# A change to a kernel

A Trainium2 kernel in raw Bass. Each change is traced through the code before it is run; then its result is given, and at the end why.

## The inputs

From the reference program:

~~~python
D_MODEL = 1024
BATCH = 1
SEQ = 256
DEPTH = 2
CHUNK = 64
Q_BLOCK = 128
ROPE_THETA = 500000.0
NORM_EPS = 1e-6
ROPE_FRACTION_DEN = 4
DSA_HEADS = 4
DSA_HEAD_DIM = 64
DSA_IDX_HEADS = 8
DSA_IDX_DIM = 64
DSA_TOPK_MAX = 256
DSA_IDX_SCALE = (DSA_IDX_HEADS * DSA_IDX_DIM) ** -0.5
DIFF_HEADS = 4
DIFF_QK_DIM = 32
DIFF_V_DIM = 2 * DIFF_QK_DIM
MLA_HEADS = 8
MLA_Q_LORA = 256
MLA_KV_LORA = 128
MLA_NOPE_DIM = 64
MLA_ROPE_DIM = 32
MLA_V_DIM = 64
D_MIX = DSA_HEADS * DSA_HEAD_DIM + DIFF_HEADS * DIFF_V_DIM + MLA_HEADS * MLA_V_DIM
IN_SPLITS = (
    DSA_HEADS * DSA_HEAD_DIM,
    DSA_HEAD_DIM,
    DSA_HEAD_DIM,
    DSA_IDX_HEADS * DSA_IDX_DIM,
    DSA_IDX_DIM,
    DSA_IDX_HEADS,
    DIFF_HEADS * 2 * DIFF_QK_DIM,
    DIFF_HEADS * 2 * DIFF_QK_DIM,
    DIFF_HEADS * DIFF_V_DIM,
    MLA_Q_LORA,
    MLA_KV_LORA,
    MLA_ROPE_DIM,
)
N_IN = sum(IN_SPLITS)
D_FF = 3584
MOE_EXPERTS = 8
MOE_TOP_K = 2
MOE_D_FF = 3584
N_DENSE = (DEPTH + 1) // 2
~~~

The reference program's inputs, by name, type and shape:

~~~text
x: float32 [1, 256, 1024]
positions: int32 [1, 256]
attn_norm: float32 [2, 1024]
w_in: float32 [2, 1024, 2152]
mla_q_norm: float32 [2, 256]
w_uq: float32 [2, 256, 768]
mla_kv_norm: float32 [2, 128]
w_ukv: float32 [2, 128, 1024]
diff_lambda_q1: float32 [2, 32]
diff_lambda_k1: float32 [2, 32]
diff_lambda_q2: float32 [2, 32]
diff_lambda_k2: float32 [2, 32]
diff_subln: float32 [2, 64]
w_out: float32 [2, 1024, 1024]
ffn_norm: float32 [2, 1024]
dense_w_gate: float32 [1, 1024, 3584]
dense_w_up: float32 [1, 1024, 3584]
dense_w_down: float32 [1, 3584, 1024]
moe_router: float32 [1, 1024, 8]
moe_w_gate: float32 [1, 8, 1024, 3584]
moe_w_up: float32 [1, 8, 1024, 3584]
moe_w_down: float32 [1, 8, 3584, 1024]
final_norm: float32 [1024]
~~~

## The kernel

This version passes the check below. Parts that the changes do not touch are left out, as marked.

~~~python
import math
from contextlib import ExitStack
import concourse.bass as bass
from concourse import mybir
from concourse.alu_op_type import AluOpType as ALU
F32 = mybir.dt.float32
F32R = mybir.dt.float32r
BF16 = mybir.dt.bfloat16
I32 = mybir.dt.int32
ACT = mybir.ActivationFunctionType
AX = mybir.AxisListType
P = 128
CHUNK = 64
# ... lines 14 to 19 left out
MASKED = -(2.0 ** 100)
TAKEN = -3.0e38
RING = 3
SLOT = 4096
ARENA = 15808
FFN_ARENA = 7168
ROWS_ROOM = 4864
PARTS = 7
EXTRA_AT = 896 + 1536 + 1536 + 1600 + 1024 + 1024 + 768 + 256 + 1024
WBANKS = 4
LISTS = ("""
X.0.0 SP.0 FL.0 SP.1 FL.1 X.0.1 FL.2 FL.3 SP.2 SP.3 X.1.0 X.1.1 N1.0 FL.4 FL.5 SP.4 SP.5 SP.6 SP.7 C1.0 AN PC.0 N1.1
SP.8 SP.9 C2.0 PC.1 SP.10 TR R.i.0 R.i.1 PI.1 SP.11 PI.0 CT.0 SP.12 PK.0 PK.1 SP.13 C1.1 QC.0.1 SP.14 R.kr.0 SP.15
SP.16 IT.0 SP.17 KIT.0 SP.18 QC.0.0 PA.1 IT.1 KIT.1 MR R.c.0 C2.1 U.idx.0.0 KV.0.1 KV.0.0 U.idx.0.1 U.idx.1.0 R.a.1
U.idx.1.1 U.idx.1.2 R.a.0 R.kr.1 U.idx.0.2 CT.1 U.idx.0.3 U.idx.1.3 PA.0 TK.1.0 MK.0.0 MK.0.1 MQ.0.0 KV.1.1 TK.0.0
R.c.1 AT.1 MQ.0.1 QC.1.1 TK.0.1 U.mla.0.3 TK.0.2 TK.0.3 KV.1.0 TK.0.4 QC.1.0 TK.1.1 TK.0.5 CB.mla.0.3 SP.19 U.mla.0.2
TP.mla.0.3 R.b.0 TK.1.2 CB.mla.0.2 U.mla.0.0 TK.0.6 PB.0 MQ.1.0 MK.1.0 MQ.1.1 MK.1.1 O.mla.0.3 TK.1.3 CB.mla.0.0 SP.20
TP.mla.0.0 AT.0 TP.mla.0.2 U.mla.1.2 U.mla.1.1 TK.1.4 U.mla.1.0 TK.0.7 O.mla.0.2 TK.1.5 SP.21 BT.0 CB.mla.1.1
CB.mla.1.0 PB.1 CB.mla.1.2 TP.mla.1.2 U.diff.0.2 TK.1.6 O.mla.0.0 TP.mla.1.1 U.diff.0.3 CB.diff.0.2 O.mla.1.2
TP.mla.1.0 U.mla.0.1 CB.diff.0.3 O.mla.1.1 TP.diff.0.2 TK.1.7 BT.1 U.diff.0.1 O.mla.1.0 TP.diff.0.3 U.dsa.0.1
O.diff.0.2 R.b.1 CB.dsa.0.1 FL.6 FL.7 TP.mla.0.1 FL.8 O.diff.0.3 TP.diff.0.1 CB.mla.0.1 CB.diff.0.1 U.diff.0.0
U.diff.1.2 O.mla.0.1 TP.dsa.0.1 O.diff.0.1 CB.diff.0.0 U.dsa.0.0 TP.diff.0.0 CB.diff.1.2 U.diff.1.0 O.dsa.0.1
TP.diff.1.2 U.diff.1.1 CB.diff.1.0 O.diff.0.0 TP.dsa.0.0 U.mla.1.3 CB.dsa.0.0 O.diff.1.2 TP.diff.1.0 CB.diff.1.1
U.dsa.1.0 O.dsa.0.0 TP.diff.1.1 U.dsa.1.1 FL.9 O.diff.1.0 CB.dsa.1.0 TP.mla.1.3 FL.10 CB.mla.1.3 D1.0 U.diff.1.3 D2.0
CB.diff.1.3 O.diff.1.1 TP.dsa.1.0 O.mla.1.3 CB.dsa.1.1 OT.0.1 TP.dsa.1.1 OT.0.0 O.dsa.1.0 TP.diff.1.3 SP.22 O.dsa.1.1
D1.1 SP.23 D2.1 O.diff.1.3 SP.24 SP.25 SP.26 SP.27 WO.0.0 OT.1.0 OT.1.1 WO.0.1 NF1.0 XF.0.0 WO.1.0 SP.28 SP.29 SP.30
WO.1.1 XF.0.1 FL.11 NF1.1 FL.12 FL.13 FL.14 FL.15
""", """
N1.0 X.0.0 X.0.1 SP.0 SP.1 N1.1 FL.0 R.kr.0 SP.2 SP.3 X.1.0 PC.0 R.kr.1 X.1.1 SP.4 SP.5 SP.6 SP.7 C1.0 FL.1 SP.8 PC.1
SP.9 C2.0 PI.1 SP.10 SP.11 PI.0 SP.12 PK.0 SP.13 SP.14 R.i.0 PK.1 SP.15 R.i.1 CT.0 SP.16 PA.1 C1.1 QC.0.0 IT.1 MR IT.0
R.c.0 C2.1 KIT.0 KV.0.1 SP.17 KIT.1 KV.0.0 U.idx.0.0 QC.0.1 U.idx.0.1 U.idx.1.0 U.idx.1.1 U.idx.1.2 CT.1 R.a.0
U.idx.1.3 R.c.1 U.idx.0.2 U.idx.0.3 PA.0 MQ.0.1 TK.1.0 MK.0.0 MK.0.1 SP.18 MQ.0.0 KV.1.1 TK.0.0 QC.1.1 TK.0.1 SP.19
TK.0.2 QC.1.0 TK.1.1 TK.0.3 U.mla.0.3 KV.1.0 CB.mla.0.3 U.mla.0.1 TK.0.4 TK.0.5 PB.0 TP.mla.0.3 CB.mla.0.1 U.mla.0.2
MK.1.1 TP.mla.0.1 MK.1.0 MQ.1.0 MQ.1.1 TK.1.2 U.mla.0.0 TK.1.3 R.b.0 O.mla.0.1 O.mla.0.3 BT.0 U.mla.1.3 TK.1.4
CB.mla.0.2 TK.1.5 SP.20 TP.mla.0.0 SP.21 TP.mla.0.2 CB.mla.0.0 AT.0 R.b.1 U.mla.1.0 U.diff.0.3 PB.1 O.mla.0.2
CB.diff.0.3 O.mla.0.0 CB.mla.1.3 TP.mla.1.0 TP.mla.1.3 U.diff.0.2 U.mla.1.2 CB.diff.0.2 CB.mla.1.0 O.mla.1.3
TP.diff.0.3 U.diff.0.0 R.a.1 O.mla.1.0 TK.0.6 BT.1 TP.diff.0.2 U.mla.1.1 CB.diff.0.0 O.diff.0.3 FL.2 TK.0.7 CB.mla.1.2
TP.mla.1.2 U.diff.0.1 TK.1.6 O.diff.0.2 CB.mla.1.1 TP.diff.0.0 U.diff.1.1 CB.diff.0.1 FL.3 O.mla.1.2 TP.mla.1.1
U.dsa.0.1 CB.diff.1.1 O.diff.0.0 TP.diff.0.1 U.diff.1.0 FL.4 O.mla.1.1 TK.1.7 FL.5 TP.diff.1.1 FL.6 AT.1 O.diff.0.1
CB.diff.1.0 U.dsa.0.0 CB.dsa.0.1 TP.dsa.0.1 O.diff.1.1 TP.diff.1.0 CB.dsa.0.0 U.dsa.1.0 U.dsa.1.1 FL.7 O.dsa.0.1
O.diff.1.0 D1.0 TP.dsa.0.0 U.diff.1.2 FL.8 TP.dsa.1.0 U.diff.1.3 O.dsa.0.0 TP.dsa.1.1 FL.9 D2.0 FL.10 CB.diff.1.2
CB.dsa.1.0 O.dsa.1.0 CB.diff.1.3 CB.dsa.1.1 OT.0.1 OT.0.0 TP.diff.1.2 SP.22 O.dsa.1.1 LR SP.23 SP.24 O.diff.1.2 SP.25
TP.diff.1.3 SP.26 WO.0.0 D1.1 O.diff.1.3 SP.27 D2.1 WO.0.1 OT.1.0 OT.1.1 XF.0.0 NF1.0 NF2.0 FL.11 HS.0.0 XF.0.1 HS.0.1
SP.28 SP.29 FL.12 WO.1.0 SP.30 WO.1.1 XF.1.0 RT.0 XF.1.1 FL.13 NF1.1 FL.14 PL.0 NF2.1 RT.1 HS.1.0 FL.15 GR.0.0 PL.1
HS.1.1 GR.0.1 GR.1.0 GR.1.1
""")
def attention_items(layer):
    words = [word.split(".") for word in LISTS[layer].split()]
    order = [(name, *[int(w) if w.isdigit() else w for w in rest]) for name, *rest in words]
    units = [item[1:] for item in order if item[0] == "U"]
    order = [(item[0], units.index(item[1:])) if item[0] in ("U", "CB", "TP", "O") else item for item in order]
    return order, units
def hybrid_block(nc, a, out):
    x = a["x"]
    S, D = x.shape[1], x.shape[2]
    DEPTH, _, NIN = a["w_in"].shape
    T, KT = S // P, D // P
    HA, DA = 4, 64
    HI, DI = 8, 64
    TOPK = min(256, S // 4)
    LAM_INIT = [0.8 - 0.6 * math.exp(-0.3 * layer) for layer in range(DEPTH)]
    IDX_SCALE = (HI * DI) ** -0.5
# ... lines 82 to 85 left out
    NF = DR // 2
# ... lines 87 to 93 left out
    PROJ = {"PC": (c_q, end), "PI": (q_i, k_i), "PK": (k_i, k_b), "PA": (q_a, q_i), "PB": (k_b, c_q)}
    LOADS = ("PC", "PI", "PK", "UP", "PA", "PB", "WO0", "WO1")
    IDXP = HI // 2
    ORDER, UNITS = zip(*[attention_items(layer) for layer in range(DEPTH)])
    NU = len(UNITS[0])
    INDEX = [[n for n in range(NU) if UNITS[layer][n][0] == "idx"] for layer in range(DEPTH)]
    NI = len(INDEX[0])
    OPENED = [("N1", 0), ("X", 0, 0), ("X", 0, 1), ("SP", 0), ("SP", 1), ("SP", 2)]
    NOT_JOBS = ("U", "R", "CB", "N1", "N2", "C1", "C2", "D1", "D2", "NF1", "NF2", "SP", "TK", "AN", "LR", "HS", "FL", "GR", "TR", "MR")
    JOB, FILL = {}, {}
    for layer in range(DEPTH):
        for item in ORDER[layer]:
            if item[0] == "FL":
# ... lines 107 to 116 left out
    for layer in range(DEPTH):
# ... lines 118 to 133 left out
    with ctx:
        def sb(name, shape, dt=F32):
            return ctx.enter_context(nc.sbuf_tensor(name, shape, dt))
# ... lines 137 to 140 left out
        with nc.sbuf_tensor("arena", [P, ARENA], F32) as arena:
            pass
        with nc.sbuf_tensor("ffn_arena", [P, FFN_ARENA], F32) as ffn_arena:
            split = [nc.sbuf_tensor(name, [P, T, 4, P], F32R) for name in ("hidT_hi", "hidT_lo")]
            split += [nc.sbuf_tensor(name, [P, D], F32R) for name in ("y_hi", "y_lo")]
            split.append(nc.sbuf_tensor("selT", [P, T, P], F32R))
            split += [nc.sbuf_tensor(name, [P, KT, S], F32R) for name in ("xU_hi", "xU_lo")]
# ... lines 148 to 150 left out
        with nc.sbuf_tensor("ahead_of_rows", [P, ROWS_ROOM], F32):
            rows = [nc.sbuf_tensor("hn_hi0", [P, D], F32R), nc.sbuf_tensor("sel", [P, T, 2 * P], F32R),
                    nc.sbuf_tensor("rowsel", [P, T, P], F32R), nc.sbuf_tensor("ident_share", [P, T, P + 2], F32R),
                    nc.sbuf_tensor("share_parts", [P, E, T, 2], F32R)]
            with rows[0] as hn_hi0, rows[1] as sel, rows[2] as rowsel, rows[3] as ident_share, rows[4] as share_parts:
                pass
        with nc.sbuf_tensor("ahead_of_hn_hi1", [P, D], F32):
            with nc.sbuf_tensor("hn_hi1", [P, D], F32R) as hn_hi1:
                pass
        with nc.sbuf_tensor("ahead_of_extra", [P, EXTRA_AT], F32):
# ... lines 161 to 164 left out
        def sem(name):
            return ctx.enter_context(nc.semaphore(name))
# ... lines 167 to 169 left out
        with nc.sbuf_tensor("hn_low", [P, T, D], F32R) as hn_low:
# ... lines 171 to 177 left out
        neg_chunk = sb("neg_chunk", [P, CHUNK])
        mask_k = sb("mask_k", [P, 2 * CHUNK], BF16)
        cgain, sgain = layer_gains[:, 0:CQ + CKV], layer_gains[:, CQ + CKV:]
        sin = sb("sin", [P, T, NF])
        stat = sb("stat", [P, 2 * (2 * DEPTH + 1), 2])
        halves_room = sb("halves_room", [P, 8])
        mhalf, half_scale = halves_room[:, 0:4], halves_room[:, 4:6]
# ... lines 185 to 189 left out
        top8 = sb("top8", [P, 8])
        wi = sb("wi", [P, T, HI])
# ... lines 192 to 220 left out
        prob = carve(3 * 2 * S).rearrange("p (b m s) -> p b m s", b=3, m=2)
        score_all = carve(T * S)
        score = score_all.rearrange("p (t s) -> p t s", t=T)
# ... lines 224 to 246 left out
        before = carve(P)
# ... lines 248 to 271 left out
        pair = [ctx.enter_context(nc.psum_tensor(f"pair{i}", [P, 2, 512], F32)) for i in range(2)]
# ... lines 273 to 294 left out
        consts_ready = sem("consts_ready")
        pool_chain = sem("pool_chain")
        dve_chain = sem("dve_chain")
# ... lines 298 to 312 left out
        logits_ready = sem("logits_ready")
        relu_done = sem("relu_done")
        index_added = sem("index_added")
# ... lines 316 to 392 left out
        def part_free(eng, part, shift=0):
            for layer in range(DEPTH):
                i = (part - LAYER_PART[layer]) // 4
                if 0 <= i < len(SPLIT_SLOTS):
                    name = SPLIT_SLOTS[i]
                    keys = [(layer, name, t) if name in PROJ else (layer, "WO", t, int(name[2])) for t in range(T)]
                    eng.wait_ge(job_done, max(JOB[key] for key in keys) + 1)
                    return
            eng.wait_ge(part_used, shift + used_up(part))
        TURNED = {key: i for i, key in enumerate(key for key in JOB if len(key) > 1 and (
            key[1] in ("X", "OT") or key[0:2] == (0, "XF")))}
# ... lines 404 to 415 left out
        def places(half, e, last):
            found = []
            for i, j in enumerate([*range(3, NCH + 1), 1, 2]):
# ... lines 419 to 422 left out
                found.append((j, e + (1 if j > 2 else 2), step, part, 0 if last else e * FFN_PARTS,
                              not (last and j == NCH), not last))
            return found
# ... lines 426 to 429 left out
        def bc(ap, shape):
            for _ in range(len(shape) - len(ap.shape)):
                ap = ap.unsqueeze(1)
            return ap.to_broadcast(shape)
        def keys(t):
            return P * (t + 1)
        ATTENDING = [[n for n in range(NU) if n not in INDEX[layer]] for layer in range(DEPTH)]
        LATER = [ORDER[0], [item for item in ORDER[1] if item not in OPENED]]
        NE = len(ATTENDING[0])
        def exp_count(layer, n):
# ... lines 440 to 445 stand in the diff
        LAST = [{unit[0:2]: n for n, unit in enumerate(UNITS[layer])} for layer in range(DEPTH)]
        def last_output(layer, t, diff=False):
            return [item[1] for item in ORDER[layer] if item[0] == "O" and UNITS[layer][item[1]][1] == t
                    and diff == (UNITS[layer][item[1]][0] == "diff")][-1]
        INVERTED = {key: i + 1 for i, key in enumerate((layer, item[1]) for layer in range(DEPTH) for item in ORDER[layer]
                                                       if item[0] == "CB" and UNITS[layer][item[1]][0] != "diff")}
        ROPES = [[item for item in ORDER[layer] if item[0] == "R"] for layer in range(DEPTH)]
        def roped_by(eng, layer, key):
            eng.wait_ge(roped, layer * len(ROPES[0]) + ROPES[layer].index(("R", *key)) + 1)
        NORMS = [("attn", 0), ("ffn", 0), ("attn", 1), ("ffn", 1), ("final", 1)]
        def norm_count(which, t):
            return NORMS.index(which) * T + t + 1
        def weighted_count(which, t, i=1):
            return 2 * T * (NORMS.index(which) - 1) + (2 * t + i + 1 if which != ("ffn", 1) else t + 1)
# ... lines 460 to 462 left out
        for layer in range(DEPTH):
            for i, c in enumerate(SPLIT_SLOTS):
                FREE[USE[(layer, c)]] = (lo_done, LAYER_PART[layer] + 4 * i + 4)
            FREE[USE[(layer, "UP")]] = (job_done, 1 + max(n for key, n in JOB.items() if key[:2] in ((layer, "QC"), (layer, "KV"))))
# ... lines 467 to 470 left out
        def _(sp):
# ... lines 472 to 565 left out
        def _(pool):
            chained = [0]
            def link(ins):
                chained[0] += 1
                ins.then_inc(pool_chain, 1)
                pool.wait_ge(pool_chain, chained[0])
# ... lines 572 to 580 left out
            pool.memset(neg_chunk[0:CHUNK, :], MASKED).then_inc(consts_ready, 1)
            pool.wait_ge(consts_ready, 1)
# ... lines 583 to 616 left out
            def rotated(ins):
                rotations[0] += 1
                ins.then_inc(roped, 1)
                pool.wait_ge(roped, rotations[0])
            def attention(layer):
                for item in ORDER[layer]:
# ... lines 623 to 668 left out
                    elif name == "NF1":
                        norm_root(("ffn", layer), t)
                        if (layer, t) == (1, 0):
# ... lines 672 to 679 left out
                            pool.iota(slots, [[P, 2], [1, P]], base=0, channel_multiplier=0,
                                      allow_small_or_imprecise_dtypes=True).then_inc(consts_ready, 1)
# ... lines 682 to 705 left out
        def _(pe):
# ... lines 707 to 749 left out
            def transpose_rows(layer, item):
# ... lines 751 to 758 left out
                else:
                    pe.wait_ge(normed, weighted_count(("attn" if name == "X" else "ffn", layer), t, i))
                transposes(b, cols(h if (layer, name) == (0, "X") else hn, t, 4 * i, 4)).then_inc(job_done, 1)
            def transpose_residual(item):
                _, t, i = item
# ... lines 764 to 766 left out
            def logits(layer, n):
                kind, t, p = UNITS[layer][n]
                S2 = logit_bank[n % 4]
                nk = keys(t)
                if n >= 4:
                    if n - 4 in INDEX[layer]:
                        pe.wait_ge(relu_done, index_count(layer, n - 4))
# ... lines 774 to 797 left out
            def attention(layer):
                for item in LATER[layer]:
# ... lines 800 to 804 left out
                    elif name in PROJ:
                        t, n = item[1], width(name)
                        b = begin(key)
                        split_product(LAYER_PART[layer] + 4 * SPLIT_SLOTS.index(name), t, b, n,
                                      [(layer, "X", t, i) for i in range(2)]).then_inc(job_done, 1)
# ... lines 810 to 819 left out
                    elif name == "QC":
                        _, t, i = item
# ... lines 822 to 827 left out
                    elif name == "KV":
                        _, t, i = item
# ... lines 830 to 834 left out
                    elif name in ("MQ", "MK"):
                        _, t, i = item
# ... lines 837 to 844 left out
                    elif name == "TP":
# ... lines 846 to 848 left out
                        if kind == "diff":
                            pe.wait_ge(combined, layer * ND + DIFFS[layer].index(n) + 1)
                        else:
                            pe.wait_ge(exp_done, exp_count(layer, n))
                        transposes(b, [prob[:, n % 3, m, tile(kb)] for m in range(1 if kind == "diff" else 2)
                                       for kb in range(t + 1)]).then_inc(job_done, 1)
# ... lines 855 to 877 left out
                    elif name == "PL":
                        t = item[1]
                        b = begin(key)
                        pe.wait_ge(consts_ready, 2)
# ... lines 882 to 888 left out
                    elif name == "WO":
                        _, t, half = item
# ... lines 891 to 972 left out
            def experts(half):
# ... lines 974 to 976 left out
                def pair_rows(pair, i, banks):
                    pe.wait_ge(sel_ready[half], pair + 1)
# ... lines 979 to 1046 left out
            pe.wait_ge(consts_ready, 1)
# ... lines 1048 to 1061 left out
        def _(act):
            def copy(o, i):
                return act.activation(o, i, ACT.Copy)
            def load_gain(which):
                act.dma_start(gain[:, :], a["norm_gains"][NORMS.index(which)]).then_inc(loaded_gain, 16)
# ... lines 1067 to 1079 left out
            def split_hi(part, shift=0, rounds=0):
# ... lines 1081 to 1087 left out
                copy(part_buffers(part, raw.shape[2])[0], raw).then_inc(hi_done, 1)
            def turn_evac(key, item):
                b = job(act, key)
                _, t, i = item
# ... lines 1092 to 1100 left out
            def attention(layer):
                for item in LATER[layer]:
# ... lines 1103 to 1124 left out
                    elif name == "TR":
                        act.wait_ge(angles_ready, 1)
                        act.activation(sin[:, :, :], ang, ACT.Sin).then_inc(trig_ready, 1)
# ... lines 1128 to 1143 left out
                    elif name == "IT":
                        b = job(act, key)
                        t = item[1]
                        copy(qiT[:, :, t * P:(t + 1) * P], b[:, :].rearrange("p (k s) -> p k s", k=4)) \
                            .then_inc(out_of(key), 1)
                    elif name == "O":
                        n = item[1]
                        kind, t, p = UNITS[layer][n]
                        if kind == "diff":
# ... lines 1153 to 1155 left out
                    elif name == "BT":
# ... lines 1157 to 1162 left out
                        copy(bT[:, :, t * P:(t + 1) * P], v[:, 2:4, :]).then_inc(out_of(key), 1)
                    elif name == "AT":
# ... lines 1165 to 1168 left out
                        copy(aT[:, 2:3, t * P:(t + 1) * P], v[:, 2:3, :]).then_inc(out_of(key), 1)
                    elif name == "QC":
# ... lines 1171 to 1174 left out
                    elif name == "MQ":
                        _, t, i = item
                        b = job(act, key)
                        copy(qcT[0:DC, 4 * i:4 * i + 4, t * P:(t + 1) * P],
                             b[0:DC, :].rearrange("p (k s) -> p k s", k=4)).then_inc(out_of(key), 1)
                    elif name == "U":
                        n = item[1]
                        kind, t, p = UNITS[layer][n]
                        nk = keys(t)
# ... lines 1184 to 1190 stand in the diff
                            act.wait_ge(max_ready, exp_count(layer, n))
                            for m in range(2):
                                src = prob[:, n % 3, m, 0:nk] if kind == "dsa" else logit_bank[n % 4][:, m, 0:nk]
                                last = act.activation(prob[:, n % 3, m, 0:nk], src, ACT.Exp,
                                                      bias=nmax[:, n, m:m + 1], accum_out=lsum[:, n, m:m + 1])
                            last.then_inc(exp_done, 1)
                    elif name == "TP":
                        n = item[1]
                        kind, t, p = UNITS[layer][n]
                        blocks = (t + 1) * (1 if kind == "diff" else 2)
                        b = job(act, key)
                        copy(pt[:, n % 2, 0:blocks, :], b[:, 0:blocks * P].rearrange("p (k s) -> p k s", k=blocks)) \
                            .then_inc(out_of(key), 1)
                    elif name == "HS":
                        _, t, i = item
# ... lines 1206 to 1210 left out
                    elif name == "LR":
                        act.dma_start(gain_cols[:, :], a["gain_cols"][1]).then_inc(loaded_router, 16)
                        act.dma_start(router, a["router"]).then_inc(loaded_router, 16)
                    elif name == "SP":
# ... lines 1215 to 1221 left out
            def hidden_turned(half, step, t, b):
                act.wait_ge(tr_done[half], step + 1)
                copy(hidT_hi[:, t, :, :], b.rearrange("p (k s) -> p k s", k=4)).then_inc(hidT_hi_ready[half], 1)
            def dense():
                for n in range(3, PARTS):
                    split_hi(DENSE_PART + n)
                for i in range(2):
                    turn_evac((0, "XF", 1, i), ("XF", 1, i))
# ... lines 1230 to 1260 left out
            def experts(half):
# ... lines 1262 to 1268 left out
                def chunk(j, n, step, part, shift, ahead, more, rounds):
# ... lines 1270 to 1280 left out
                    if j == GATES_AT and spreads(half, n):
                        act.wait_ge(rowsel_turned[half], spread_count(half, n))
                        copy(selT[:, :, :], sel_bank[:, 0:T * GW].rearrange("p (t n) -> p t n", t=T)[:, :, 0:P]) \
# ... lines 1284 to 1288 left out
                    if j == NCH:
# ... lines 1290 to 1293 left out
                        for c in range(2):
# ... lines 1295 to 1299 left out
                            else:
                                copy(result[:, rows], down_bank[c]).then_inc(result_ready, 1)
# ... lines 1302 to 1316 left out
                for place in opening(half):
                    chunk(*place, 0)
                for e in range(E - 1):
                    for place in places(half, e, False):
                        chunk(*place, 16 * (PER_EXPERT // RING) * e)
# ... lines 1322 to 1327 stand in the diff
            act.wait_ge(normed, weighted_count(("ffn", 1), 1))
            load_gain(("final", 1))
            for n in range(3, PARTS):
                split_hi(MOE_PART + n)
            experts(0)
# ... lines 1333 to 1343 left out
                    act.activation(stat[:, i - 1, 0:1], stat[:, i - 1, 1:2], ACT.Sqrt).then_inc(rms_ready, 1)
        @block.vector
        def _(dve):
            chained = [0]
            def link(ins):
# ... lines 1349 to 1354 stand in the diff
                i = norm_count(which, t)
                dve.wait_ge(squares_ready, i)
                scalar2(stat[:, i - 1, 1:2], stat[:, i - 1, 0:1], 1.0 / D, EPS, ALU.mult, ALU.add) \
                    .then_inc(mean_ready, 1)
            def weighted(which, t, i):
                half = slice(512 * i, 512 * i + 512)
                if (t, i) == (0, 0):
                    dve.wait_ge(loaded_gain, 16 * NORMS.index(which))
                dve.tensor_tensor(hn[:, t, half], h[:, t, half], gain[:, half], ALU.mult).then_inc(normed, 1)
            def norm(which, t):
                i = norm_count(which, t)
                dve.wait_ge(rms_ready, i)
                if t == 0:
                    dve.wait_ge(loaded_gain, 16 * NORMS.index(which))
                return dve.scalar_tensor_tensor(out=final[:, t, :] if which[0] == "final" else hn[:, t, :], in0=h[:, t, :], scalar=stat[:, i - 1, 0:1],
                                                in1=gain[:, :], op0=ALU.mult, op1=ALU.mult)
            def split_lo(part, shift=0):
                _, _, raw = part_source(part)
# ... lines 1373 to 1375 left out
            def turn_evac(key, item):
                b = job(dve, key)
                _, t, i = item
                if key[0:2] == (0, "X"):
# ... lines 1380 to 1398 left out
            def angles():
# ... lines 1400 to 1404 left out
                link(scalar2(turns, ang, 1.0 / TWO_PI, ROUND, ALU.mult, ALU.add))
                link(dve.tensor_scalar(turns, turns, ROUND, None, ALU.subtract))
                for part in PI_PARTS:
                    link(dve.scalar_tensor_tensor(out=ang, in0=turns, scalar=-part, in1=ang,
                                                  op0=ALU.mult, op1=ALU.add))
                link(dve.tensor_scalar(angc, ang, math.pi / 2, None, ALU.add))
                link(scalar2(turns, angc, math.pi, -TWO_PI, ALU.is_gt, ALU.mult))
                link(dve.tensor_tensor(angc, angc, turns, ALU.add))
# ... lines 1413 to 1415 left out
                dve.tensor_reduce(lams, lamp, AX.X, ALU.add).then_inc(lam_sums, 1)
            def lambdas():
                dve.wait_ge(lam_exp, 1)
                for layer in range(DEPTH):
                    link(dve.tensor_tensor(lam[:, layer:layer + 1], lame[:, layer, 0:1], lame[:, layer, 1:2],
# ... lines 1421 to 1455 stand in the diff
                dve.wait_ge(logits_ready, layer * NU + n + 1)
                src = logit_bank[n % 4][:, :, 0:nk]
                if kind == "dsa":
                    dst = prob[:, n % 3, :, 0:nk]
                    link(dve.tensor_tensor(dst, src, bc(score[:, t, 0:nk], [P, 2, nk]), ALU.add))
                    src = dst
                dve.tensor_reduce(nmax[:, n, :], src, AX.X, ALU.max, negate=True).then_inc(max_ready, 1)
# ... lines 1463 to 1465 left out
            def choose(t, key):
# ... lines 1467 to 1472 left out
                link(dve.memset(top[:, t, 2:8], TAKEN))
                link(dve.match_replace(out=lg2[:, t, :], in_to_replace=top[:, t, :], in_values=lg[:, t, :],
                                       imm_value=TAKEN))
                dve.tensor_scalar(chosen[:, t, :], lg2[:, t, :], 0.5 * TAKEN, None, ALU.is_lt).then_inc(chosen_ready, 1)
            def place_tile(t, key):
                b = job(dve, key)
                link(dve.scalar_tensor_tensor(out=rank[:, t, :], in0=b[:, 0:E], scalar=1.0, in1=chosen[:, t, :],
                                              op0=ALU.add, op1=ALU.mult))
                dve.sem_inc(out_of(key), 1)
                link(dve.tensor_scalar(place[:, :, t], rank[:, t, :], -1.0, None, ALU.add))
# ... lines 1483 to 1489 left out
            def attention(layer):
                for item in LATER[layer]:
                    name, key = item[0], (layer, *item)
                    if name == "N1":
# ... lines 1494 to 1496 left out
                    elif (layer, name) == (1, "NF2"):
                        t = item[1]
                        dve.wait_ge(residual_ready, norm_count(("ffn", 1), t) - T)
                        dve.wait_ge(loaded_gain, 16 * NORMS.index(("ffn", 1)))
# ... lines 1501 to 1519 left out
                    elif name == "C2":
# ... lines 1521 to 1530 left out
                    elif name == "CT":
# ... lines 1532 to 1535 left out
                    elif name == "KIT":
# ... lines 1537 to 1539 left out
                    elif name == "PB":
# ... lines 1541 to 1545 left out
                    elif name == "KV":
                        _, t, i = item
# ... lines 1548 to 1552 left out
                    elif name == "MK":
                        _, t, i = item
                        b = job(dve, key)
                        dve.tensor_copy(kcT[0:DC, 4 * i:4 * i + 4, t * P:(t + 1) * P],
                                        b[0:DC, :].rearrange("p (k s) -> p k s", k=4)).then_inc(out_of(key), 1)
# ... lines 1558 to 1564 stand in the diff
                        n = item[1]
                        kind, t, p = UNITS[layer][n]
                        nk = keys(t)
                        if kind == "diff":
                            dve.wait_ge(exp_done, exp_count(layer, n))
                            p0, p1 = prob[:, n % 3, 0, 0:nk], prob[:, n % 3, 1, 0:nk]
# ... lines 1571 to 1574 left out
                            dve.scalar_tensor_tensor(out=p0, in0=p1, scalar=share, in1=p0,
                                                     op0=ALU.mult, op1=ALU.add).then_inc(combined, 1)
                    elif name == "O":
                        n = item[1]
                        kind, t, p = UNITS[layer][n]
                        if kind != "diff":
                            b = job(dve, key)
                            dve.wait_ge(sums_inverted, INVERTED[layer, n])
                            dst = hn[:, t, 512 + 128 * p:640 + 128 * p].rearrange("p (m d) -> p m d", m=2) \
                                if kind == "mla" else \
# ... lines 1585 to 1589 left out
                    elif name == "D1":
# ... lines 1591 to 1593 left out
                        emptied(dve, (layer, "O", last_o))
                        link(dve.tensor_tensor(kiT, o, o, ALU.mult))
                        link(dve.tensor_reduce(dstat[:, t, 0, :], kiT.rearrange("p (h d) -> p h d", h=HB), AX.X, ALU.add))
                        scalar2(dstat[:, t, 1, :], dstat[:, t, 0, :], 1.0 / (2 * DB), EPS, ALU.mult, ALU.add) \
                            .then_inc(d_mean, 1)
                    elif name == "D2":
# ... lines 1600 to 1605 left out
                    elif name == "WO":
                        _, t, half = item
                        b = job(dve, key)
                        v = h[:, t, 512 * half:512 * half + 512]
                        dve.tensor_tensor(v, v, b[:, :], ALU.add).then_inc(out_of(key), 1)
# ... lines 1611 to 1616 left out
                    elif name == "AN":
                        angles()
                    elif name == "TR":
                        lambdas()
                    elif name == "SP":
                        split_lo(LAYER_PART[layer] + item[1])
                    elif name == "RT":
                        choose(item[1], key)
                    elif name == "HS":
                        _, t, i = item
                        half = slice(512 * i, 512 * i + 512)
                        dve.wait_ge(hn_hi_ready, 2 * t + i + 1)
                        dve.scalar_tensor_tensor(out=hn_lo[t][:, half], in0=hn[:, t, half],
                                                 scalar=stat[:, norm_count(("ffn", 1), t) - 1, 0:1],
                                                 in1=hn_hi[t][:, half].bitcast(F32), op0=ALU.mult, op1=ALU.subtract) \
                            .then_inc(hn_split, 1)
# ... lines 1633 to 1639 stand in the diff
                dve.scalar_tensor_tensor(out=hid[:, t, :], in0=up_bank[t], scalar=inverse_rms(("ffn", 0), t),
                                         in1=sg[:, t, :], op0=ALU.mult, op1=ALU.mult).then_inc(hid_ready[0], 1)
            def hidden(half, step, t, used):
                dve.wait_ge(part_used, used)
# ... lines 1644 to 1649 left out
            def dense():
                for n in range(3, PARTS):
                    split_lo(DENSE_PART + n)
                for i in range(2):
                    turn_evac((0, "XF", 1, i), ("XF", 1, i))
                base = DENSE_PART - 4
                for j in range(NCH + 1):
# ... lines 1657 to 1661 left out
                    def add_down(c, used):
                        dve.wait_ge(part_used, used)
                        for t in range(T):
                            v = h[:, t, 512 * c:512 * c + 512]
                            dve.tensor_tensor(v, v, dense_down[c][t], ALU.add).then_inc(dense_added, 1)
# ... lines 1667 to 1676 left out
                    if j == NCH:
                        for n in range(3):
                            split_lo(LAYER_PART[1] + n)
                        for t in range(T):
                            for c in range(2):
# ... lines 1682 to 1686 left out
                                dve.tensor_tensor(v, v, last_down[c][t], ALU.add).then_inc(dense_added, 1)
# ... lines 1688 to 1699 left out
            def experts(half):
# ... lines 1701 to 1726 left out
                def add_result(n, t, banks=spread_bank):
                    for c in range(2):
                        dve.wait_ge(spread_done[half], spread_count(half, n) * 4 + (2 * t + c - 3))
                        v = h[:, t, 512 * c:512 * c + 512]
                        dve.tensor_tensor(v, v, banks[t][c], ALU.add).then_inc(added[half], 1)
                def chunk(j, n, step, part, shift, ahead, more, e=None):
# ... lines 1733 to 1747 left out
                    if j == GATES_AT and spreads(half, n):
                        dve.wait_ge(selT_ready[half], spread_count(half, n))
                        dve.tensor_reduce(gate, sel_bank[:, 0:T * GW].rearrange("p (t n) -> p t n", t=T)[:, :, P:GW],
                                          AX.XY, ALU.add).then_inc(gate_ready[half], 1)
# ... lines 1752 to 1763 left out
                def find_result_rows():
# ... lines 1765 to 1778 left out
                    scalar2(row_at, picked, -1.0, 0.0, ALU.add, ALU.max).then_inc(row_at_ready, 1)
                def add_rows(k):
                    for t in range(T):
                        dve.wait_ge(rows_in[t], 16 * (k + 1))
                        dve.scalar_tensor_tensor(out=h[:, t, :], in0=final[:, t, :], scalar=row_gate[:, k, t:t + 1],
                                                 in1=h[:, t, :], op0=ALU.mult, op1=ALU.add).then_inc(rows_added, 1)
# ... lines 1785 to 1841 left out
            with dve.If(more > 0):
                experts(1)
                for t in range(T):
                    i = norm_count(("final", 1), t)
                    dve.wait_ge(squares_ready, T + i)
                    scalar2(stat[:, i - 1, 1:2], stat[:, i - 1, 0:1], 1.0 / D, EPS, ALU.mult, ALU.add)                         .then_inc(mean_ready, 1)
# ... lines 1848 to 1892 left out
~~~

## The check

Each version is built for the chip and then run in the instruction-level simulator with its race detector on. The run must end, and the outputs must be finite and agree with the reference within bounds. A version can fail by a data race, a semaphore race, a deadlock, NaN or inf, wrong values, a read of memory that it has not written, or a refusal by the build. The simulator fills memory that was never written with NaN and refuses most reads of bytes that still belong to an earlier tile.

## Change 1, to the kernel above

~~~diff
--- before.py
+++ after.py
@@ -440,6 +440,9 @@
             return layer * NE + ATTENDING[layer].index(n) + 1
         def index_count(layer, n):
             return layer * NI + INDEX[layer].index(n) + 1
+        def index_step(layer, n, m):
+            i = INDEX[layer].index(n)
+            return 2 * layer * NI + 4 * (i // 2) + 2 * m + i % 2 + 1
         DIFFS = [[n for n in range(NU) if UNITS[layer][n][0] == "diff"] for layer in range(DEPTH)]
         ND = len(DIFFS[0])
         FIRST = [{unit[0:2]: n for n, unit in reversed(list(enumerate(UNITS[layer])))} for layer in range(DEPTH)]
@@ -1184,7 +1187,7 @@
                         if kind == "idx":
                             act.wait_ge(logits_ready, layer * NU + n + 1)
                             if n - 3 in INDEX[layer]:
-                                act.wait_ge(index_added, index_count(layer, n - 3))
+                                act.wait_ge(index_added, index_step(layer, n - 3, 1))
                             act.activation(prob[:, n % 3, :, 0:nk], logit_bank[n % 4][:, :, 0:nk], ACT.Relu) \
                                 .then_inc(relu_done, 1)
                         else:
@@ -1322,6 +1325,8 @@
                 for place in places(half, E - 1, True):
                     chunk(*place, 0)
             act.dma_start(gain_cols[:, :], a["gain_cols"][0]).then_inc(loaded_gain_cols, 16)
+            act.wait_ge(consts_ready, 1)
+            copy(sin[:, 0, 0:4], mhalf)
             attention(0)
             dense()
             attention(1)
@@ -1349,6 +1354,11 @@
                 chained[0] += 1
                 ins.then_inc(dve_chain, 1)
                 dve.wait_ge(dve_chain, chained[0])
+            def chain(ins):
+                chained[0] += 1
+                ins.then_inc(dve_chain, 1)
+                return chained[0]
+            summed, taken_from = [0, 0], [0, 0]
             def scalar2(o, i, s1, s2, op0, op1):
                 return dve.tensor_scalar(o, i, s1, s2, op0, op1)
             def mean(which, t):
@@ -1421,35 +1431,47 @@
                                            ALU.subtract))
                     link(scalar2(lam[:, layer:layer + 1], lam[:, layer:layer + 1], -1.0, -LAM_INIT[layer],
                                  ALU.mult, ALU.add))
-            def index_unit(layer, n):
-                _, t, p = UNITS[layer][n]
-                nk = keys(t)
-                dve.wait_ge(relu_done, index_count(layer, n))
-                acc = score[:, t, 0:nk]
+            def index_pair(layer, pair):
+                tiles = [UNITS[layer][n][1] for n in pair]
                 for m in range(2):
-                    i = 4 * (p // 2) + 2 * m + p % 2
-                    rel = prob[:, n % 3, m, 0:nk]
-                    if n == FIRST[layer]["idx", t] and m == 0:
-                        ins = dve.tensor_scalar(acc, rel, wi[:, t, i:i + 1], None, ALU.mult)
-                    else:
-                        ins = dve.scalar_tensor_tensor(out=acc, in0=rel, scalar=wi[:, t, i:i + 1], in1=acc,
-                                                       op0=ALU.mult, op1=ALU.add)
-                    if m == 0:
-                        link(ins)
-                ins.then_inc(index_added, 1)
-                dve.wait_ge(index_added, index_count(layer, n))
-                if n == LAST[layer]["idx", t]:
-                    dve.tensor_scalar(score[:, t, 0:nk - CHUNK], score[:, t, 0:nk - CHUNK], IDX_SCALE, None,
-                                      ALU.mult)
-                    link(dve.scalar_tensor_tensor(out=score[:, t, nk - CHUNK:nk], in0=score[:, t, nk - CHUNK:nk],
-                                                  scalar=IDX_SCALE, in1=neg_chunk[:, :], op0=ALU.mult,
-                                                  op1=ALU.add))
-            def select_round(t, r):
-                v = score[:, t, 0:keys(t)]
-                link(dve.max(top8[:, :], v))
-                link(dve.match_replace(out=v, in_to_replace=top8[:, :], in_values=v, imm_value=TAKEN))
+                    for n in pair:
+                        _, t, p = UNITS[layer][n]
+                        i = 4 * (p // 2) + 2 * m + p % 2
+                        acc, rel = score[:, t, 0:keys(t)], prob[:, n % 3, m, 0:keys(t)]
+                        if m == 0:
+                            dve.wait_ge(relu_done, index_count(layer, n))
+                        if n == FIRST[layer]["idx", t] and m == 0:
+                            ins = dve.tensor_scalar(acc, rel, wi[:, t, i:i + 1], None, ALU.mult)
+                        else:
+                            dve.wait_ge(index_added, summed[t])
+                            ins = dve.scalar_tensor_tensor(out=acc, in0=rel, scalar=wi[:, t, i:i + 1], in1=acc,
+                                                           op0=ALU.mult, op1=ALU.add)
+                        ins.then_inc(index_added, 1)
+                        summed[t] = index_step(layer, n, m)
+                if pair[1] == INDEX[layer][-1]:
+                    for t in tiles:
+                        dve.wait_ge(index_added, summed[t])
+                        open_keys = score[:, t, 0:keys(t) - CHUNK]
+                        dve.tensor_scalar(open_keys, open_keys, IDX_SCALE, None, ALU.mult)
+                    for t in tiles:
+                        own = score[:, t, keys(t) - CHUNK:keys(t)]
+                        taken_from[t] = chain(dve.scalar_tensor_tensor(out=own, in0=own, scalar=IDX_SCALE, in1=neg_chunk[:, :],
+                                                                       op0=ALU.mult, op1=ALU.add))
+            def select_round(r):
+                v = [score[:, t, 0:keys(t)] for t in range(T)]
+                best = [top8[:, :], wi[:, 0, :]]
+                found = []
+                for t in range(T):
+                    dve.wait_ge(dve_chain, taken_from[t])
+                    found.append(chain(dve.max(best[t], v[t])))
+                for t in range(T):
+                    dve.wait_ge(dve_chain, found[t])
+                    taken_from[t] = chain(dve.match_replace(out=v[t], in_to_replace=best[t], in_values=v[t], imm_value=TAKEN))
                 if r == TOPK // 8 - 1:
-                    link(scalar2(v, v, 0.5 * TAKEN, MASKED, ALU.is_gt, ALU.mult))
+                    for t in range(T):
+                        dve.wait_ge(dve_chain, taken_from[t])
+                        last = scalar2(v[t], v[t], 0.5 * TAKEN, MASKED, ALU.is_gt, ALU.mult)
+                    link(last)
             def unit_max(layer, n):
                 kind, t, p = UNITS[layer][n]
                 nk = keys(t)
@@ -1558,7 +1580,9 @@
                     elif name == "U":
                         n = item[1]
                         if UNITS[layer][n][0] == "idx":
-                            index_unit(layer, n)
+                            i = INDEX[layer].index(n)
+                            if i % 2:
+                                index_pair(layer, INDEX[layer][i - 1:i + 1])
                         else:
                             unit_max(layer, n)
                     elif name == "CB":
@@ -1633,7 +1657,7 @@
                     elif name == "PL":
                         place_tile(item[1], key)
                     elif name == "TK":
-                        select_round(item[1], item[2])
+                        select_round(item[1])
             def dense_hidden(j, t, used):
                 dve.wait_ge(part_used, used)
                 dve.wait_ge(silu_ready[0], T * j + t + 1)
~~~

### Trace

1. The hunks, in diff order.
   - `index_step(layer, n, m)` is a new count for `index_added`: 16 per layer instead of 8.
   - The act `U` idx branch waits for `index_step(layer, n - 3, 1)` before Relu overwrites `prob[:, n % 3]`.
   - act startup waits for `consts_ready` 1 and copies `mhalf` into `sin[:, 0, 0:4]`.
   - DVE gains `chain`, which increments `dve_chain` without waiting, plus the Python lists `summed` and `taken_from`.
   - `index_unit` becomes `index_pair`. It touches `score`, `prob`, `wi`, `neg_chunk`, `index_added` and `dve_chain`.
   - `select_round(t, r)` becomes `select_round(r)`, which handles both tiles, with `wi[:, 0, :]` as the second top-8 buffer.
   - The DVE `U` idx branch calls `index_pair` on every odd index.
   - The `TK` branch calls `select_round(item[1])`.

2. Units by number, read from `LISTS`. Layer 0 idx order is 0.0, 0.1, 1.0, 1.1, 1.2, 0.2, 0.3, 1.3, so n = 0..7 have tiles 0,0,1,1,1,0,0,1. Layer 1 idx order is 0.0, 0.1, 1.0, 1.1, 1.2, 1.3, 0.2, 0.3, giving tiles 0,0,1,1,1,1,0,0. The diff leaves `LISTS` alone.

3. `index_step` against the real increments, with NI = 8.
   - Pair (0,1): m=0 gives 1, 2 and m=1 gives 3, 4.
   - Pair (2,3): 5, 6, 7, 8.
   - Pair (6,7): 13, 14, 15, 16.
   - Layer 1 starts at 2*8 = 16, so its first step is 17.

   Each `ins.then_inc(index_added, 1)` is issued in this very order, so the numbers match.

4. Can the pairing deadlock with act? Relu of n=3 waits for step (0,1) = 3. Pair (0,1) needs only Relus 0 and 1, which are issued earlier. Relu of n=5 waits for step (2,1) = 7. Pair (2,3) needs Relu 3, whose own wait is 3. Relu of n=7 waits for step (4,1) = 11, and pair (4,5) needs Relu 5. Every wait points to an earlier pair, so no cycle appears. On the PE side, `relu_done` for n-4 is met by act alone.

5. Accumulation inside a pair on one tile, pair (0,1) of layer 0. n=0, m=0 is `tensor_scalar` into `score[:, 0]`, and `summed[0]` becomes 1. n=1, m=0 waits for 1, and `summed[0]` becomes 2. n=0, m=1 waits for 2, and n=1, m=1 waits for 3. In the mixed pair (4,5) the two tiles carry separate values: tile 1 waits for 8 from pair (2,3), tile 0 waits for 4. These orders hold.

6. The closing block of `index_pair` in layer 0: the pair is (6,7), so `tiles` is [0, 1]. Open keys are [0, 64) for tile 0 and [0, 192) for tile 1; own keys are the last 64 of each. These ranges are disjoint. Both tiles are scaled once and `taken_from` holds both counts.

7. The same block in layer 1: `pair[1] == INDEX[layer][-1]` holds for pair (6,7), whose units are `idx.0.2` and `idx.0.3`. So `tiles` is [0, 0]. What runs:
   - `dve.wait_ge(index_added, summed[0])`, then `tensor_scalar` in place on `score[:, 0, 0:64]`.
   - The same wait with the same already-met value, then the same in-place `tensor_scalar` on the same bytes.
   - Two `scalar_tensor_tensor` in place on `score[:, 0, 64:128]`. `chain` gives them counts but puts no wait between them.

   Does anything order the second read after the first write? `index_added` counts only the accumulations, and `chain` does not wait. The Trainium skill's VectorE page says the DRAIN does not make a same-engine read-after-write safe and that a semaphore is needed. So this is a read-after-write on the same memory with no ordering. Tile 1 also gets neither its scale nor `neg_chunk` in layer 1, so its causal masking in the index scores is missing.

8. The `TK` items: `TK.t.r` still has t first, so `item[1]` is the tile, 0 or 1. TOPK = min(256, 64) = 64, and the closing branch needs r == 7. The 16 calls pass only 0 or 1. First call `TK.1.0` runs r=1, a middle call `TK.0.4` runs r=0, the last `TK.1.7` runs r=1. Two consequences follow: 16 rounds run on both tiles and take 128 keys instead of 64, and `scalar2(..., 0.5 * TAKEN, MASKED, ...)` with `link(last)` never runs.

9. Ordering inside those rounds: `max` of tile t waits for `taken_from[t]`, and `match_replace` waits for `found[t]`. `wi[:, 0, :]` is overwritten by `max` of tile 1 only after the tile 0 `max` has waited for a chained instruction that follows the wait for all tile 0 sums, so in layer 0 its readers are done. Whether layer 1 rewrites `wi` before its sums is in omitted lines. Within rounds no hazard shows.

10. After the rounds in layer 0: the last `match_replace` on tiles 0 and 1 are only chained. The list continues `TK.1.7 BT.1 U.diff.0.1 O.mla.1.0 TP.diff.0.3 U.dsa.0.1`. Does DVE wait on `dve_chain` before `U.dsa.0.1`? `BT` and `TP` are act evacuations; `unit_max` for diff is a `tensor_reduce` with `max_ready`; the printed start of `O.mla` waits for its job and `sums_inverted`, its remainder being omitted. `U.dsa.0.1` waits for `logits_ready` of n=18 and then reads `score[:, 0, 0:128]` in the `tensor_tensor`. The `link` there waits only afterwards. Before the change every round ended in `link`. Here no printed wait covers the write of `score`, so a second unordered read-after-write appears, already in layer 0.

11. The act addition: `copy(sin[:, 0, 0:4], mhalf)` reads [P,4] and writes [P,4], legal in SBUF. The writer of `mhalf` is in omitted lines. The later `ACT.Sin` rewrites `sin` on the same engine; this stays a side remark.

12. Numbers if the races did no harm: in layer 0, tile 0 has 128 keys and all 128 are taken, so its mask is about -3e38 everywhere and the dsa softmax becomes uniform. Tile 1 mixes -3e38 on chosen keys with raw scores on the others, the opposite of the intended choice. All finite, but wrong.

13. Ranking: the race of step 10 would be met during layer 0, and that of step 7 is certain in layer 1 from the printed lines alone. Both come before any output is compared. The wrong selection of step 8 is certain too, but shows only at the comparison. The forecast is that the race detector stops the run on `score`, with wrong values as the runner-up.

Verdict before the run: it fails with a data race (chance of passing: 2 in 100).

### Result

The version failed with a data race.

~~~text
RaceCondition: Single-core race (core 0)
READ(arena) without proper synchronization with prior op WRITE(arena) which is DVE instruction #198, but this READ is only synchronized with DVE instructions through #197.
Prior Instruction I-20115 : DVE MatchReplace wait:S[dve_chain]>=85 out=[dt.float32@arena_set+15296:[[15808, 128], [1, 128]]] in=[dt.float32@top8_set:[[8, 128], [1, 8]], dt.float32@arena_set+15296:[[15808, 128], [1, 128]]] imm_value=-3e+38  update:S[dve_chain]++1
Current Instruction I-20124 : DVE TensorTensor wait:S[logits_ready]>=19 out=[dt.float32@arena_set+13760:[[15808, 128], [256, 2], [1, 128]]] in=[dt.float32@pair1_set:[[1024, 128], [256, 2], [1, 128]], dt.float32@arena_set+15296:[[15808, 128], [0, 2], [1, 128]]] op=AluOpType.add  update:S[dve_chain]++1
  F
~~~

## Trying a fix

Steps 10, 8 and 7 hold. `U.dsa.0.1` is I-20124, reading `score` at 15296 after #198, the unwaited MatchReplace I-20115. Passing the round number, once per `TK.0.r`, restores `link(last)` before each layer's first dsa unit; `range(T)` closes both tiles in layer 1.

~~~diff
--- before.py
+++ after.py
@@ -1433,5 +1433,5 @@
                                  ALU.mult, ALU.add))
             def index_pair(layer, pair):
-                tiles = [UNITS[layer][n][1] for n in pair]
+                tiles = range(T)
                 for m in range(2):
                     for n in pair:
@@ -1658,5 +1658,6 @@
                         place_tile(item[1], key)
                     elif name == "TK":
-                        select_round(item[1])
+                        if item[1] == 0:
+                            select_round(item[2])
             def dense_hidden(j, t, used):
                 dve.wait_ge(part_used, used)
~~~

Eight paired rounds take 64 keys per tile, and the closing round waits for the last mask write, which in queue order covers tile 0 too. `TK.0.0` follows all idx units and `TK.0.7` precedes every dsa unit in both lists, whereas `TK.1.7` follows `U.dsa.0.1` in layer 1. In layer 1 each tile is scaled once. The remaining risk is the left-out writer of `wi`, reused as a top-8 buffer, and faults later than the first stop. Chance of passing: 88 in 100.

The patched version passed the check.

The patched version passed in the simulator and was not run on a chip. The patch cures the fault: both tiles get 8 rounds, and the closing mask is made and waited for. The pass does not prove `tiles = range(T)` alone, since no run tested the two hunks apart. Tile 1's rounds give up their own places, because the `TK.1.r` items now issue nothing on DVE.

## Why change 1 failed

The deciding rule shows in the message, and the Trainium skill's VectorE page agrees that the DRAIN after each op does not make such a pair safe: a read-after-write between two DVE instructions needs a wait that covers the write, or an explicit drain. Before the change each tile's own closing round ended in `link`, so its mask was complete before DVE went on to a dsa unit of that tile.

That page also measured that one intervening DVE op removes the stale read, and several stand between this pair. A chip would still be harmed, because by the code 128 keys per tile are taken and the mask is never formed (not run).

The trace in hindsight. The forecast was right, by the right cause. Step 10 decided it, on top of step 8, by naming the unordered `score` write and the read in `U.dsa.0.1`.

Step 10 left part of `O` open and step 11 the writer of `mhalf`, both on left-out lines. The result settles the first: nothing between ordered the read. Step 9's question on `wi` in layer 1 rests on left-out lines too; the patched version kept that buffer and passed without a race.

Step 7's second fault, `tiles` equal to [0, 0] in layer 1, was not reached by the first run. The patched version closes both tiles there with `range(T)`. The wrong values of step 12 were never compared, because the race ended the run.

To carry over. When a function loses a parameter and its calls come from a schedule string, parse the string's items again and run the first and last call, checking that the final-round branch and its wait are still reached. When code pairs neighbouring items, check in every layer's list that a block which takes its tiles from the last pair still reaches, once each, all the tiles that it must close.
